# A change to a kernel

A Trainium2 kernel in Tile for eight cores. Each change is traced through the code before it is run; then its result is given, and at the end why.

## The inputs

From the reference program:

~~~python
D_MODEL = 1024
BATCH = 1
SEQ = 512
DEPTH = 1
CHUNK = 64
CONV_WIDTH = 31
CONV_DIM = D_MODEL
RWKV_DIM = D_MODEL
RWKV_HEAD = 64
RWKV_HEADS = RWKV_DIM // RWKV_HEAD
DECAY_LORA = 64
AAA_LORA = 64
GATE_LORA = 128
D_FF = 4 * D_MODEL
N_BRANCH = 2
RMS_EPS = 1e-6
LN_EPS = 1e-5
GN_EPS = 64e-5
RWKV_COLS = 3 * RWKV_DIM + DECAY_LORA + AAA_LORA + GATE_LORA
IN_COLS = 2 * CONV_DIM + RWKV_COLS + N_BRANCH * D_MODEL
kernel_name = 'hybrid_conformer_rwkv7_adaln_block'
_first_inputs = setup_float32
_narrow_inputs = setup_float32
~~~

The reference program's inputs, by name, type and shape, before any split over the cores:

~~~text
x: bfloat16 [1, 512, 1024]
c: bfloat16 [1, 1024]
w_ada: bfloat16 [1, 1024, 6144]
b_ada: bfloat16 [1, 6144]
g_norm1: bfloat16 [1, 1024]
w_in: bfloat16 [1, 1024, 7424]
conv_w: bfloat16 [1, 31, 1024]
conv_b: bfloat16 [1, 1024]
conv_ln_g: bfloat16 [1, 1024]
conv_ln_b: bfloat16 [1, 1024]
w_conv_pw: bfloat16 [1, 1024, 1024]
b_conv_pw: bfloat16 [1, 1024]
rwkv_mix: bfloat16 [1, 3328]
rwkv_w0: bfloat16 [1, 1024]
rwkv_w2: bfloat16 [1, 64, 1024]
rwkv_a0: bfloat16 [1, 1024]
rwkv_a2: bfloat16 [1, 64, 1024]
rwkv_g2: bfloat16 [1, 128, 1024]
rwkv_k_k: bfloat16 [1, 1024]
rwkv_k_a: bfloat16 [1, 1024]
rwkv_r_k: bfloat16 [1, 16, 64]
rwkv_gn_g: bfloat16 [1, 1024]
rwkv_gn_b: bfloat16 [1, 1024]
w_rwkv_o: bfloat16 [1, 1024, 1024]
w_out: bfloat16 [1, 1024, 1024]
g_norm2: bfloat16 [1, 1024]
w_ff1: bfloat16 [1, 1024, 4096]
w_ff2: bfloat16 [1, 4096, 1024]
g_final: bfloat16 [1024]
~~~

## The kernel

This version passes the check below. Parts that the changes do not touch are left out, as marked.

~~~python
import math
import numpy as np
import ml_dtypes
from concourse import mybir
import concourse.bass as bass
BF = mybir.dt.bfloat16
F32 = mybir.dt.float32
ACT = mybir.ActivationFunctionType
ALU = mybir.AluOpType
GROUPS = [list(range(8))]
A_DEC = math.exp(-0.5)
def input_shard_spec():
    ax = ("core_a", "core_b", "hbm")
    return {
        "conv_w": (None, None, ax),
        "conv_b": (None, ax),
        "rwkv_w0": (None, ax),
        "rwkv_w2": (None, None, ax),
        "rwkv_a0": (None, ax),
        "rwkv_a2": (None, None, ax),
        "rwkv_g2": (None, None, ax),
        "rwkv_k_k": (None, ax),
# ... lines 23 to 29 left out
def _consts():
# ... lines 31 to 44 left out
    parts = {
# ... lines 46 to 57 left out
        "mD": sl * b16,
        "i64": (pp == f64).astype(np.float32),
    }
    off, cols, arrs = {}, 0, []
    for k, v in parts.items():
        off[k] = (cols, v.shape[1])
        cols += v.shape[1]
        arrs.append(v)
    return off, np.concatenate(arrs, 1).astype(ml_dtypes.bfloat16)
def kernel(tc, ins, outs):
    E = mybir.EngineType
    with tc.sbuf_pool(name="sb", bufs=1) as sb, tc.psum_pool(name="ps", bufs=1) as psp:
        stages = _body(tc, ins, outs, sb, psp)
        full, base = {E.PE, E.SP, E.Activation, E.DVE}, {E.PE, E.SP}
        for engines in (full, full, base, base):
            with tc.manual_schedule(engines=engines):
                next(stages, None)
def _body(tc, ins, outs, sb, psp):
    from concourse.kernels.custom_comms import mesh
    nc = tc.nc
    ins = {k: v[:] for k, v in ins.items()}
    out = outs[0]
    off, carr = _consts()
    cdram = nc.inline_tensor(carr, name="kconsts")
    V, S, G, PE, SP = nc.vector, nc.scalar, nc.gpsimd, nc.tensor, nc.sync
    SYNC = mybir.DependencyInfo(mybir.DependencyClass.Sync, mybir.DependencyReason.DATA)
    I32 = mybir.dt.int32
    cnt = [0]
    def T(shape, dt=BF, name=None, tag=None, bufs=None):
        if tag is None:
            return sb.tile(shape, dt, name=name)
        return sb.tile(shape, dt, name=name, tag=tag, bufs=bufs or 1)
    def P(tag, shape, dt=F32, bufs=None):
        cnt[0] += 1
        return psp.tile(shape, dt, tag=tag, name=f"{tag}{cnt[0]}", bufs=bufs)
    def PA(shape, dt=F32):
        return P("A", shape, dt, bufs=3)
    def PB(shape, dt=F32):
        return P("B", shape, dt, bufs=5)
    def gate(dma, after):
        tc.add_manual_dep(dma.ins, after.ins.name, SYNC, reason="gate")
        return dma
    RK = 0.375 ** 0.5
    def rsq(va, y, t):
        V.tensor_scalar(y.bitcast(I32), va.bitcast(I32), -0.5, 1594420397.0, ALU.mult, ALU.add)
        V.tensor_tensor(t, y, y, ALU.mult)
        V.tensor_tensor(t, t, va, ALU.mult)
        V.scalar_tensor_tensor(t, t, -2.0431732493, t, ALU.add, ALU.mult)
        V.scalar_tensor_tensor(y, t, 1.8761839244, y, ALU.add, ALU.mult)
    x_t = T([128, 4, 1024], BF, "x_t", "s_x")
    def ldx(eng, a):
        eng.dma_start(out=x_t[:, a, :], in_=ins["x"][0][a * 128:(a + 1) * 128, :])
    crow = T([8, 128], BF, "crow")
    idt = T([128, 128], BF, "idt")
    K = T([128, carr.shape[1]], BF, "K")
    wrm = T([128, 1], F32, "wrm")
    V.memset(wrm[:], 0.0)
    S.activation(wrm[:], wrm[:], ACT.Exp)
    ldx(SP, 0)
    SP.dma_start(out=crow[:], in_=ins["c"][0].rearrange("(r f) -> r f", f=128))
    SP.dma_start(out=idt[:], in_=cdram[:, 0:128])
    ldx(SP, 2)
    ldx(S, 1)
    ldx(S, 3)
    pidS = SP.partition_id()
    ada1 = T([128, 8, 256], BF, "ada1", "s_ada1")
    SP.dma_start(out=ada1[:], in_=ins["w_ada"][0][:, bass.ds(pidS * 256, 256)].rearrange("(k p) c -> p k c", p=128))
    xo = T([64, 1024], BF, "xo")
    SP.dma_start(out=xo[:], in_=ins["x"][0][bass.ds(pidS * 64, 64), :])
    SP.dma_start(out=K[:], in_=cdram[:])
    ident = idt[:]
    def C(name, n=None):
        o, w = off[name]
        v = K[:, o:o + w]
        if n is not None:
            v = v.unsqueeze(1).to_broadcast([128, n, w])
        return v
    ones = T([128, 512], BF, "ones")
    V.memset(ones[:], 1.0)
    R1 = T([12, 128], BF, "R1")
    SP.dma_start(out=R1[0:3, :], in_=ins["rwkv_mix"][0, 0:3072].rearrange("(r f) -> r f", f=1024)[:, bass.ds(pidS * 128, 128)])
    SP.dma_start(out=R1[3:5, :], in_=ins["rwkv_mix"][0, 3072:3328].rearrange("(r f) -> r f", f=128))
    w2a2 = T([128, 128], BF, "w2a2")
    SP.dma_start(out=w2a2[0:64, :], in_=ins["rwkv_w2"][0])
    SP.dma_start(out=w2a2[64:128, :], in_=ins["rwkv_a2"][0])
    R2 = T([96, 128], BF, "R2")
    Rc = T([32, 128], BF, "Rc")
    V.memset(Rc[:], 0.0)
    cw = ins["conv_w"][0]
    SP.dma_start(out=Rc[0:15, :].rearrange("j (two c) -> j two c", two=2), in_=cw[0:30, 0:64].rearrange("(j two) c -> j two c", two=2))
    SP.dma_start(out=Rc[15:16, 0:64], in_=cw[30:31, 0:64])
    SP.dma_start(out=Rc[16:31, 64:128], in_=cw[0:30, 64:128].rearrange("(j two) c -> j two c", two=2)[:, 0, :])
    SP.dma_start(out=Rc[16:31, 0:64], in_=cw[0:30, 64:128].rearrange("(j two) c -> j two c", two=2)[:, 1, :])
    SP.dma_start(out=Rc[31:32, 64:128], in_=cw[30:31, 64:128])
    g2 = T([128, 128], BF, "g2")
    SP.dma_start(out=g2[:], in_=ins["rwkv_g2"][0])
    G.dma_start(out=R2[0:48, :], in_=ins["b_ada"][0].rearrange("(r f) -> r f", f=128))
    G.dma_start(out=R2[48:56, :], in_=ins["g_norm1"][0].rearrange("(r f) -> r f", f=128))
    w0r = T([1, 128], BF, "w0r")
    for i, nm in enumerate(["rwkv_a0", "rwkv_k_k", "rwkv_k_a"]):
        G.dma_start(out=R1[5 + i:6 + i, :], in_=ins[nm])
    G.dma_start(out=w0r[:], in_=ins["rwkv_w0"])
    G.dma_start(out=R1[8:9, :], in_=ins["rwkv_r_k"].rearrange("a h j -> a (h j)"))
    G.dma_start(out=R1[9:10, :], in_=ins["rwkv_gn_g"])
    G.dma_start(out=R1[10:11, :], in_=ins["rwkv_gn_b"])
    G.dma_start(out=R1[11:12, :], in_=ins["conv_b"])
    ss1 = T([128, 5], F32, "ss1")
    V.memset(ss1[:], 1024.0)
    sqd = T([128, 2, 1024], BF, "sqd", "s_dg")
    def sq_act(a):
        S.activation(sqd[:, 0, :], x_t[:, a, :], ACT.Square, accum_out=ss1[:, a:a + 1])
    sq_act(0)
    sq_act(2)
    pc = PA([128, 8], BF)
    PE.transpose(pc[:], crow[:], idt[0:8, 0:8])
    ccol = T([128, 8], F32, "ccol")
    ce = T([128, 8], F32, "ce")
    sc = T([128, 8], BF, "sc")
    V.tensor_copy(ccol[:], pc[:])
    V.tensor_scalar(ce[:], ccol[:], -1.0, 80.0, ALU.mult, ALU.min)
    S.activation(ce[:], ce[:], ACT.Exp)
    V.scalar_tensor_tensor(sqd[:, 1, :], x_t[:, 1, :], 1.0, x_t[:, 1, :], ALU.mult, ALU.mult, accum_out=ss1[:, 1:2])
    V.tensor_scalar(ce[:], ce[:], 1.0, None, ALU.add)
    V.reciprocal(ce[:], ce[:])
    V.tensor_tensor(sc[:], ccol[:], ce[:], ALU.mult)
    sq_act(3)
    def warm(n):
        pw = PB([128, 512])
        for _ in range(n):
            PE.matmul(pw[:], lhsT=ones[:, 0:128], rhs=ones[:], start=True, stop=True)
    warm(6)
    pm = PA([128, 2])
    for q in range(2):
        for k in range(8):
            PE.matmul(pm[:, q:q + 1], lhsT=ada1[:, k, q * 128:(q + 1) * 128], rhs=sc[:, k:k + 1], start=k == 0, stop=k == 7)
    mod1 = T([128, 2], F32, "mod1")
    i_mod1 = V.tensor_copy(mod1[:], pm[:])
    mg1 = T([128, 8, 2], F32, "mg1")
    mesh.tile_mesh_allgather_device(tc, mg1[:], mod1[:], "R p f -> S p R f", replica_groups=GROUPS)
    V.scalar_tensor_tensor(sqd[0:64, 1, :], xo[:], 1.0, xo[:], ALU.mult, ALU.mult, accum_out=ss1[0:64, 4:5])
    p2 = PA([128, 56], BF)
    PE.transpose(p2[:], R2[0:56, :], idt[0:56, 0:56])
    col2 = T([128, 96], F32, "col2")
    wt = {}
    wgrp = [T([128, 4, 8, 128], BF, f"wg{i}", f"s_w{i}") for i in range(2)]
    wslot = {"k": (0, 0), "r": (0, 1), "v": (0, 2), "za": (0, 3), "zb": (1, 0), "gc": (1, 1), "gr": (1, 2)}
    def load_w(name, off_c):
        g_, i_ = wslot[name]
        t = wgrp[g_][:, i_]
        src = ins["w_in"][0][:, bass.ds(pidS * 128 + off_c, 128)]
        wt[name] = t
        return SP.dma_start(out=t, in_=src.rearrange("(k p) c -> p k c", p=128))
    t = T([128, 8, 256], BF, "w_lora", "s_lora")
    gate(SP.dma_start(out=t[:], in_=ins["w_in"][0][:, 5120:5376].rearrange("(k p) c -> p k c", p=128)), i_mod1)
    wt["wa"], wt["g"] = t[:, :, 0:128], t[:, :, 128:256]
    load_w("k", 3072)
    load_w("r", 2048)
    va1 = T([128, 5], F32, "va1")
    rs1 = T([128, 5], F32, "rs1")
    tn1 = T([128, 5], F32, "tn1")
    V.tensor_scalar(va1[:], ss1[:], RK / 1024, RK * 1e-6, ALU.mult, ALU.add)
    rsq(va1[:], rs1[:], tn1[:])
    xs = T([128, 4, 1024], BF, "xs", "s_xs")
    xso = T([64, 1024], BF, "xso", "s_l")
    S.activation(xso[:], xo[:], ACT.Copy, scale=rs1[0:64, 4:5])
    for a in range(3):
        V.tensor_scalar(xs[:, a, :], x_t[:, a, :], rs1[:, a:a + 1], None, ALU.mult)
    S.activation(xs[:, 3, :], x_t[:, 3, :], ACT.Copy, scale=rs1[:, 3:4])
    V.tensor_copy(col2[:, 0:56], p2[:])
    warm(3)
    pxs = [PB([128, 2, 512], BF) for _ in range(4)]
    pho = [PA([128, 4, 64], BF) for _ in range(2)]
    def trx(a):
        for k in range(8):
            PE.transpose(pxs[k // 2][:, k % 2, a * 128:(a + 1) * 128], xs[:, a, k * 128:(k + 1) * 128], ident)
    trx(0)
    for k in range(8):
        PE.transpose(pho[k // 4][:, k % 4, :], xso[:, k * 128:(k + 1) * 128], idt[0:64, 0:64])
    for a in range(1, 4):
        trx(a)
    md = T([128, 48], F32, "md")
    V.tensor_tensor(md[:, 0:16], mg1[:].rearrange("p a b -> p (a b)"), col2[:, 0:16], ALU.add)
    s1 = T([128, 8], F32, "s1")
    V.scalar_tensor_tensor(s1[:], md[:, 8:16], 1.0, col2[:, 48:56], ALU.add, ALU.mult)
    ho = T([128, 8, 64], BF, "ho", "b14")
    def mod_evac(e, dst, src, k):
        if e:
            S.activation(dst, src, ACT.Identity, bias=md[:, k:k + 1], scale=s1[:, k:k + 1])
        else:
            V.tensor_scalar(dst, src, s1[:, k:k + 1], md[:, k:k + 1], ALU.mult, ALU.add)
    for k in range(8):
        mod_evac(k // 4, ho[:, k, :], pho[k // 4][:, k % 4, :], k)
    plo = PA([128, 2, 64])
    for j, nm in enumerate(("wa", "g")):
        for k in range(8):
            PE.matmul(plo[:, j, :], lhsT=wt[nm][:, k, :], rhs=ho[:, k, :], start=k == 0, stop=k == 7)
    hT = T([128, 8, 512], BF, "hT", "s_hT")
    KORD = [2, 0, 3, 6, 1, 7, 4, 5]
    def hev(k):
        mod_evac(1 - k // 2 % 2, hT[:, k, :], pxs[k // 2][:, k % 2, :], k)
    for k in (2, 0, 3, 1):
        hev(k)
    lo = T([128, 2, 64], BF, "lo")
    i_lo = V.tensor_copy(lo[:], plo[:])
    lall = T([128, 2, 8, 64], BF, "lall", "s_l")
    mesh.tile_mesh_allgather_device(tc, lall[:], lo[:], "R p a f -> S p a R f", replica_groups=GROUPS, stream="l")
# ... lines 264 to 268 left out
    V.tensor_copy(col1[:], p1[:])
    pcl = PA([128, 32], BF)
    PE.transpose(pcl[:], Rc[:], idt[0:32, 0:32])
    colc = T([128, 32], F32, "colc")
    V.tensor_copy(colc[:], pcl[:])
    i64t = C("i64")
    dg = T([128, 2, 16, 64], BF, "dg", "s_dg")
    last = [i_lo]
    for nm, o_ in (("zb", 1024), ("v", 4096), ("za", 0), ("gc", 5376), ("gr", 6400)):
        gate(load_w(nm, o_), last[0])
    pre = T([128, 16], F32, "pre")
    V.tensor_scalar(pre[:, 5:10], col1[:, 0:5], -1.0, 1.0, ALU.mult, ALU.add)
    V.tensor_scalar(pre[:, 0:1], col1[:, 5:6], 0.5, None, ALU.mult)
    V.tensor_scalar(pre[:, 2:3], col1[:, 6:7], -1.0, None, ALU.mult)
    V.tensor_scalar(pre[:, 3:4], col1[:, 7:8], 0.5, None, ALU.mult)
    V.tensor_scalar(pre[:, 4:5], col1[:, 7:8], -0.5, 1.0, ALU.mult, ALU.add)
    ha0, nkk, hka, ika = pre[:, 0:1], pre[:, 2:3], pre[:, 3:4], pre[:, 4:5]
    rkc, gng, gnb, c_cb = [col1[:, i:i + 1] for i in range(8, 12)]
    mixc = {n: col1[:, i:i + 1] for i, n in enumerate(["r", "k", "v", "wa", "g"])}
    omix = {n: pre[:, 5 + i:6 + i] for i, n in enumerate(["r", "k", "v", "wa", "g"])}
    yield
    queue = []
    def fill(n):
        while n > 0 and queue:
            kind, f = queue.pop(0)
            f()
            if kind:
                n -= 1
    def need(key):
        while key not in st:
            assert queue, key
            kind, f = queue.pop(0)
            f()
    def pmm(p, name, k):
        kk = KORD[k]
        PE.matmul(p[:], lhsT=wt[name][:, kk, :], rhs=hT[:, kk, :], start=k == 0, stop=k == 7)
    def proj(name, alloc=PB):
        p = alloc([128, 512])
        for k in range(8):
            pmm(p, name, k)
        return p
    def sm_a(name, p, u):
        S.activation(u[:], p[:], ACT.Copy, scale=omix[name])
    def sm_b(name, p, u):
        V.scalar_tensor_tensor(u[:, 1:512], p[:, 0:511], mixc[name], u[:, 1:512], ALU.mult, ALU.add)
    def shift_mix(name, p):
        u = T([128, 512], BF, "u_" + name, {"wa": "b10", "g": "b11"}.get(name))
        sm_a(name, p, u)
        sm_b(name, p, u)
        return u
    st = {}
    def q_proj(name):
        def mk(k):
            def f():
                if k == 0:
                    st["p" + name] = PA([128, 512])
                pmm(st["p" + name], name, k)
            return f
        for k in range(8):
            queue.append((1, mk(k)))
    def q_op(f):
        queue.append((0, f))
    u_r = T([128, 512], BF, "u_r")
    u_v = T([128, 512], BF, "u_v")
    tz = T([128, 512], BF, "tz", "b12")
    def o_sm(nm, u):
        def f():
            sm_a(nm, st["p" + nm], u)
            sm_b(nm, st["p" + nm], u)
            st["u_" + nm] = 1
        return f
    def o_tz():
        S.activation(tz[:], st["pzb"][:], ACT.Tanh, scale=0.5)
    q_proj("r")
    q_proj("zb")
    q_op(o_sm("r", u_r))
    q_op(o_tz)
    q_proj("v")
    q_op(o_sm("v", u_v))
    p_k = proj("k")
    u_wa = T([128, 512], BF, "u_wa", "b10")
    wa_raw = lall[:, 0].rearrange("p r f -> p (r f)")
    g_raw = lall[:, 1].rearrange("p r f -> p (r f)")
    i_ua = V.tensor_scalar(u_wa[:], wa_raw, omix["wa"], None, ALU.mult)
    V.scalar_tensor_tensor(u_wa[:, 1:512], wa_raw[:, 0:511], mixc["wa"], u_wa[:, 1:512], ALU.mult, ALU.add)
    for i in range(2):
        for j in range(16):
            gate(G.tensor_scalar(dg[:, i, j, :], i64t, colc[:, 16 * i + j:16 * i + j + 1], 1.0, ALU.mult, ALU.mult), i_ua)
    tw = T([64, 512], BF, "tw", "b0")
    S.activation(tw[:], u_wa[0:64, :], ACT.Tanh)
    fill(2)
    pa_ = PB([128, 512])
    PE.matmul(pa_[:], lhsT=w2a2[64:128, :], rhs=u_wa[64:128, :], start=True, stop=True)
# ... lines 362 to 373 left out
    S.activation(tha[:], pa_[:], ACT.Tanh, bias=ha0, scale=0.5)
    fill(6)
    pcc = [PB([128, 4, 65]) for _ in range(2)]
    for i in range(2):
# ... lines 378 to 399 left out
    def tok_bcast(p, src, blocks):
        for b in blocks:
            for h in range(2):
                PE.matmul(p[h * 64:h * 64 + 64, (b - blocks[0]) * 128:(b - blocks[0] + 1) * 128], lhsT=src[:, b, h:h + 1].to_broadcast([128, 64]), rhs=ident, start=True, stop=True)
    fill(3)
    prr = PB([128, 512])
    tok_bcast(prr, rrb, range(4))
    AR = T([128, 8, 2, 64], BF, "AR")
    def c3(t_):
        return t_[:].rearrange("p (n t) -> p n t", t=64)
    V.tensor_tensor(AR[:, :, 0, :], c3(kneg), Ep[:, :, 0:64], ALU.mult)
    V.tensor_tensor(ab[:], prr[:], ab[:], ALU.mult)
    bh = T([128, 512], BF, "bh")
    V.tensor_tensor(c3(bh), c3(ab), Em[:], ALU.mult)
    dd = T([128, 8], F32, "dd")
    V.memset(dd[:, 7:8], 1.0)
# ... lines 416 to 419 left out
    V.tensor_tensor(dd[:, 0:3], dd[:, 0:3], pcc[0][:, 1:4, 0], ALU.subtract)
    V.tensor_tensor(dd[:, 4:7], dd[:, 4:7], pcc[1][:, 1:4, 0], ALU.subtract)
    S.activation(dd[:, 0:7], dd[:, 0:7], ACT.Exp, scale=-A_DEC)
    fill(5)
    big = {}
    R3 = T([40, 128], BF, "R3")
    for i, nm in enumerate(["g_norm2", "conv_ln_g", "conv_ln_b", "b_conv_pw"]):
        SP.dma_start(out=R3[8 * i:8 + 8 * i, :], in_=ins[nm][0].rearrange("(r f) -> r f", f=128))
    SP.dma_start(out=R3[32:40, :], in_=ins["g_final"].rearrange("(r f) -> r f", f=128))
    hist = []
    def paced(dma):
        if len(hist) >= 2:
            gate(dma, hist[-2])
        hist.append(dma)
    def load_big(nm):
        t = T([128, 8, 1024], BF, nm, "s_pw" if nm == "w_conv_pw" else None)
        for q_ in range(4):
            paced(SP.dma_start(out=t[:, q_ * 2:q_ * 2 + 2, :], in_=ins[nm][0][q_ * 256:(q_ + 1) * 256, :].rearrange("(k p) c -> p k c", p=128)))
        big[nm] = t
    load_big("w_conv_pw")
    load_big("w_rwkv_o")
    ada2 = T([128, 8, 512], BF, "ada2", "s_ada2")
    for q_ in range(2):
        paced(SP.dma_start(out=ada2[:, q_ * 4:q_ * 4 + 4, :], in_=ins["w_ada"][0][q_ * 512:(q_ + 1) * 512, bass.ds(pidS * 512 + 2048, 512)].rearrange("(k p) c -> p k c", p=128)))
    load_big("w_out")
    def blk(n):
        return n // 2, (n % 2) * 64
    RA, Lp = [], []
    for h in range(2):
        hs = slice(h * 64, h * 64 + 64)
        t = PB([128, 4, 64])
        for n in range(8):
            b, o = blk(n)
            PE.matmul(t[o:o + 64, b, :], lhsT=bh[hs, n * 64:n * 64 + 64], rhs=AR[hs, n, 0, :], start=True, stop=True)
        RA.append(t)
        t = PB([128, 4, 64])
        for n in range(8):
            b, o = blk(n)
            PE.matmul(t[o:o + 64, b, :], lhsT=AR[hs, n, 0, :], rhs=bh[hs, n * 64:n * 64 + 64], start=True, stop=True)
        Lp.append(t)
    DT, D, Lr, ET32, ET64, Z, X = [], [], [], [], [], [], []
    for h in range(2):
        for lst, nm, src, mk in ((DT, "DT", RA, "mDT"), (D, "D", Lp, "mD")):
            t = T([128, 4, 64], BF, f"{nm}{h}")
            V.tensor_tensor(t[:], src[h][:], C(mk, 4), ALU.mult)
            lst.append(t)
        t = T([128, 4, 64], BF, f"Lr{h}")
        S.copy(t[:], RA[h][:])
        Lr.append(t)
    fill(3)
    yield
    for h in range(2):
        t = T([128, 4, 64], BF, f"Z1{h}")
        G.tensor_tensor(t[:], DT[h][:], C("i64", 4), ALU.add)
        Z.append(t)
    for nm, lst in (("mE32T", ET32), ("mE64T", ET64)):
        for h in range(2):
            t = T([128, 4, 64], BF, f"{nm}{h}")
            G.tensor_tensor(t[:], Lr[h][:], C(nm, 4), ALU.mult)
            lst.append(t)
    def smm(dst, l, r, eye=None):
        for b in range(4):
            for o in (0, 64):
                if eye is not None:
                    PE.matmul(dst[o:o + 64, b, :], lhsT=eye[o:o + 64, b, :], rhs=i64t[o:o + 64, :], start=True, stop=False)
                PE.matmul(dst[o:o + 64, b, :], lhsT=l[o:o + 64, b, :], rhs=r[o:o + 64, b, :], start=eye is None, stop=True)
    def evac(e, dst, src):
        if e == 0:
            V.tensor_copy(dst, src)
        else:
            S.copy(dst, src)
    step = [0]
    def hop(copies, adds, between=None, bal=False):
        step[0] += 1
        res, pend = [], []
        for h in range(2):
            cs, as_ = copies(h), adds(h)
            pc_ = pa2 = None
            if cs:
                pc_ = PB([128, len(cs), 4, 64])
                for j, (l, r, e) in enumerate(cs):
                    smm(pc_[:, j], l, r, e)
            if as_:
                pa2 = PB([128, len(as_), 4, 64])
                for j, (l, r, z) in enumerate(as_):
                    smm(pa2[:, j], l, r)
            out_ = []
            if cs:
                t = T([128, len(cs), 4, 64], BF, f"ic{step[0]}_{h}", f"ic{h}", 3)
                evac(h if bal else 1, t[:], pc_[:])
                out_ += [t[:, j] for j in range(len(cs))]
            if as_:
                t = T([128, len(as_), 4, 64], BF, f"ia{step[0]}_{h}", f"ia{h}", 3)
                for j, (l, r, z) in enumerate(as_):
                    V.tensor_tensor(t[:, j], pa2[:, j], z[:], ALU.add)
                out_ += [t[:, j] for j in range(len(as_))]
            res.append(out_)
        if between:
            between()
        return res
    AV = T([128, 4, 2, 128], BF, "AV")
    bT = T([128, 4, 128], BF, "bT")
    kT = T([128, 4, 128], BF, "kT")
    vT = T([128, 4, 128], BF, "vT")
    kf = T([128, 512], BF, "kf", "b4")
    kp_ = T([128, 512], BF, "kp_")
    kh = T([128, 512], BF, "kh")
    KM, LMr = [None, None], [None, None]
    def aux_k():
        V.tensor_scalar(kf[:], tha[:], hka, ika, ALU.mult, ALU.add)
        V.tensor_tensor(kp_[:], u_k[:], kf[:], ALU.mult)
        V.tensor_tensor(c3(kh), c3(kp_), Em[:], ALU.mult)
    def aux_r():
        need("u_r")
        V.tensor_tensor(AR[:, :, 1, :], c3(u_r), Ep[:, :, 1:65], ALU.mult)
    def aux_AV():
        pt = PB([128, 4, 128], BF)
        for n in range(8):
            b, o = blk(n)
            PE.transpose(pt[o:o + 64, b, :], AR[:, n, 0, :], ident)
        S.copy(AV[:, :, :, 0:64], pt[:].rearrange("p b (h j) -> p b h j", h=2))
    def aux_T(dst, src):
        pt = PB([128, 4, 128], BF)
        for b in range(4):
            PE.transpose(pt[:, b, :], src[:, b * 128:(b + 1) * 128], ident)
        S.copy(dst[:], pt[:])
    def aux_vT():
        need("u_v")
        pt = PB([128, 4, 128])
        for b in range(4):
            PE.matmul(pt[:, b, :], lhsT=u_v[:, b * 128:(b + 1) * 128], rhs=C("cen"), start=True, stop=True)
        S.copy(vT[:], pt[:])
    def aux_KM(h):
        hs = slice(h * 64, h * 64 + 64)
        t = PB([128, 4, 128])
        for n in range(8):
            b, o = blk(n)
            PE.matmul(t[o:o + 64, b, :], lhsT=kh[hs, n * 64:n * 64 + 64], rhs=AR[hs, n, :, :], start=True, stop=True)
        km = T([128, 4, 128], BF, f"KM{h}")
        mk = K[:, off["su"][0]:off["su"][0] + 128].unsqueeze(1).to_broadcast([128, 4, 128])
        V.tensor_tensor(km[:], t[:], mk, ALU.mult)
        KM[h] = km
    def aux_LM(h):
        hs = slice(h * 64, h * 64 + 64)
        t = PB([128, 4, 64])
        for n in range(8):
            b, o = blk(n)
            PE.matmul(t[o:o + 64, b, :], lhsT=bh[hs, n * 64:n * 64 + 64], rhs=AR[hs, n, 1, :], start=True, stop=True)
        km = T([128, 4, 64], BF, f"LM{h}")
        V.tensor_tensor(km[:], t[:], C("incl", 4), ALU.mult)
        LMr[h] = km
    def aux_pl():
        pl = PB([128, 4, 2, 64])
        for h in range(2):
            for n in range(8):
                b, o = blk(n)
                PE.matmul(pl[o:o + 64, b, h, :], lhsT=KM[h][o:o + 64, b, 0:64], rhs=vT[o:o + 64, b, h * 64:h * 64 + 64], start=True, stop=True)
        S.copy(AV[:, :, :, 64:128], pl[:])
    Zp = [T([128, 544], BF, f"zp{i}") for i in range(2)]
    for i in range(2):
# ... lines 580 to 588 left out
    def o_zc():
        V.tensor_scalar(tz[:], tz[:], 0.5, 0.5, ALU.mult, ALU.add)
        V.tensor_tensor(Zp[0][0:64, 30:542], st["pza"][0:64, :], tz[0:64, :], ALU.mult)
        V.tensor_tensor(Zp[1][64:128, 30:542], st["pza"][64:128, :], tz[64:128, :], ALU.mult)
    def o_zs():
        V.tensor_copy(Zp[0][64:128, 0:542], Zp[0][0:64, 1:543])
        S.copy(Zp[1][0:64, 0:542], Zp[1][64:128, 1:543])
    def q_conv(j0, j1):
        def mk(j):
            def f():
                if j == 0:
                    st["pcv"] = PA([128, 512])
                for i in range(2):
                    PE.matmul(st["pcv"][i * 64:i * 64 + 64, :], lhsT=dg[:, i, j, :], rhs=Zp[i][:, 2 * j:2 * j + 512], start=j == 0, stop=j == 15)
            return f
        for j in range(j0, j1):
            queue.append((1, mk(j)))
    def o_cv():
        S.activation(snz, st["pcv"][:].rearrange("p (d t) -> p d t", t=64), ACT.Identity, bias=c_cb)
        mesh.tile_mesh_alltoall_device(tc, rcz, snz, replica_groups=GROUPS, stream="z")
    tts = {}
    def o_gate(i, nm):
        def f():
            tt = T([128, 512], BF, "t_" + nm)
            S.activation(tt[:], st["p" + nm][:], ACT.Tanh, scale=0.5)
            tts[nm] = tt
        return f
    def o_gate2(i, nm):
        def f():
            V.tensor_scalar(sng[:, :, i, :], tts[nm][:].rearrange("p (d t) -> p d t", t=64), 0.5, 0.5, ALU.mult, ALU.add)
            if i == 1:
                mesh.tile_mesh_alltoall_device(tc, rcg.rearrange("p r a t -> p r (a t)"), sng.rearrange("p r a t -> p r (a t)"), replica_groups=GROUPS, stream="g")
        return f
# ... lines 622 to 629 left out
    def o_g1():
        V.tensor_scalar(u_g[:], g_raw, omix["g"], None, ALU.mult)
        V.scalar_tensor_tensor(u_g[:, 1:512], g_raw[:, 0:511], mixc["g"], u_g[:, 1:512], ALU.mult, ALU.add)
    def o_g2():
        S.activation(tg[:], u_g[:], ACT.Tanh, scale=0.5)
        V.tensor_scalar(tg[:], tg[:], 0.5, 0.5, ALU.mult, ALU.add)
    def o_g3():
        st["pgg"] = PA([128, 512])
        PE.matmul(st["pgg"][:], lhsT=g2[:], rhs=tg[:], start=True, stop=True)
        V.tensor_tensor(rk[:], u_r[:], kp_[:], ALU.mult)
        V.tensor_scalar(brk[:], C("bo"), rkc, None, ALU.mult)
    def o_g4():
        S.copy(gg[:], st["pgg"][:])
        st["pbn"] = PA([128, 512])
        PE.matmul(st["pbn"][:], lhsT=brk[:], rhs=rk[:], start=True, stop=True)
        S.activation(G1[:], st["pgg"][:], ACT.Copy, scale=gng)
        st["G1"] = 1
    def o_g5():
        V.tensor_tensor(bon[:], st["pbn"][:], u_v[:], ALU.mult)
        V.scalar_tensor_tensor(B2[:], bon[:], gnb, gg[:], ALU.add, ALU.mult)
        st["B2"] = 1
    q_proj("za")
    q_op(o_zc)
    q_op(o_g1)
    q_op(o_zs)
    q_conv(0, 4)
    q_op(o_g2)
    q_conv(4, 8)
    q_op(o_g3)
    q_conv(8, 12)
    q_op(o_g4)
    q_conv(12, 16)
    q_op(o_g5)
    q_op(o_cv)
    q_proj("gc")
    q_op(o_gate(0, "gc"))
    q_proj("gr")
    q_op(o_gate2(0, "gc"))
    q_op(o_gate(1, "gr"))
    q_op(o_gate2(1, "gr"))
    aux_k()
    aux_r()
    def btw(n, *fs):
        def f():
            fill(n)
            for g_ in fs:
                g_()
        return f
    D2 = hop(lambda h: [(DT[h], D[h], None), (D[h], DT[h], None)], lambda h: [], btw(4), bal=True)
    q = hop(lambda h: [(D2[h][1], D2[h][0], None), (D2[h][0], D2[h][1], None)], lambda h: [(D2[h][0], Z[h], Z[h])], btw(4, aux_AV))
    q2 = hop(lambda h: [(q[h][1], q[h][0], None)], lambda h: [(q[h][0], q[h][2], q[h][2])], btw(4, lambda: aux_T(bT, bh)))
    q3 = hop(lambda h: [(q2[h][1], q2[h][0], q2[h][1])], lambda h: [(q2[h][0], q2[h][1], q2[h][1])], btw(4, lambda: aux_T(kT, kh)))
    aux_KM(0)
    f32_ = hop(lambda h: [(ET32[h], q3[h][0], None)], lambda h: [], btw(4, aux_vT), bal=True)
    aux_KM(1)
    q4 = hop(lambda h: [], lambda h: [(q3[h][1], f32_[h][0], q3[h][0]), (f32_[h][0], q3[h][1], q3[h][1])], btw(4))
    aux_pl()
    f64_ = hop(lambda h: [(ET64[h], q4[h][0], None)], lambda h: [], btw(4), bal=True)
    aux_LM(0)
    zf = hop(lambda h: [], lambda h: [(f64_[h][0], q4[h][1], q4[h][1])], btw(4))
    aux_LM(1)
    ZF = [zf[h][0] for h in range(2)]
    WU = []
    pwu = []
    for h in range(2):
        t = PB([128, 4, 128])
        for n in range(8):
            b, o = blk(n)
            PE.matmul(t[o:o + 64, b, :], lhsT=ZF[h][o:o + 64, b, :], rhs=AV[o:o + 64, b, h, :], start=True, stop=True)
        w = T([128, 4, 128], BF, f"WU{h}")
        evac(h, w[:], t[:])
        WU.append(w)
    fill(3)
    Gm = T([128, 8, 64], BF, "Gm")
    Hs = T([128, 8, 64], F32, "Hs")
    Q = T([128, 8, 64], BF, "Q")
    Y1 = T([128, 8, 64], F32, "Y1")
    for par in range(2):
        o = par * 64
        t = PB([128, 4, 64])
        for b in range(4):
            for h in range(2):
                PE.matmul(t[h * 64:h * 64 + 64, b, :], lhsT=WU[h][o:o + 64, b, 0:64], rhs=bT[o:o + 64, b, h * 64:h * 64 + 64], start=True, stop=True)
        V.tensor_tensor(Gm[:, par::2, :], t[:], C("i64", 4), ALU.add)
        t = PB([128, 4, 64])
        for b in range(4):
            for h in range(2):
                hh = slice(h * 64, h * 64 + 64)
                PE.matmul(t[hh, b, :], lhsT=bT[o:o + 64, b, hh], rhs=WU[h][o:o + 64, b, 64:128], start=True, stop=False)
                PE.matmul(t[hh, b, :], lhsT=kT[o:o + 64, b, hh], rhs=vT[o:o + 64, b, hh], start=False, stop=True)
        V.tensor_tensor(Hs[:, par::2, :], t[:], dd[:, par::2].unsqueeze(2).to_broadcast([128, 4, 64]), ALU.mult)
    St = T([128, 8, 64], BF, "St")
    G.memset(St[:, 0, :], 0.0)
    V.tensor_copy(St[:, 1, :], Hs[:, 0, :])
    def qmm(par):
        o = par * 64
        t = PB([128, 4, 64])
        for b in range(4):
            for h in range(2):
                PE.matmul(t[h * 64:h * 64 + 64, b, :], lhsT=WU[h][o:o + 64, b, 0:64], rhs=LMr[h][o:o + 64, b, :], start=True, stop=True)
        return t
    def ymm(par):
        o = par * 64
        t = PB([128, 4, 64])
        for b in range(4):
            for h in range(2):
                hh = slice(h * 64, h * 64 + 64)
                PE.matmul(t[hh, b, :], lhsT=WU[h][o:o + 64, b, 64:128], rhs=LMr[h][o:o + 64, b, :], start=True, stop=False)
                PE.matmul(t[hh, b, :], lhsT=vT[o:o + 64, b, hh], rhs=KM[h][o:o + 64, b, 64:128], start=False, stop=True)
        return t
# ... lines 740 to 747 left out
    gb = T([128, 4, 2], BF, "gb")
    Y1f = Y1[:].rearrange("p n t -> p (n t)")
    def gn_a(n0, n1):
        cs = slice(n0 * 64, n1 * 64)
        w = (n1 - n0) * 64
        pY = PB([128, w])
        for n in range(n0, n1):
            for h in range(2):
                hh = slice(h * 64, h * 64 + 64)
                PE.matmul(pY[hh, (n - n0) * 64:(n - n0) * 64 + 64], lhsT=St[hh, n, :], rhs=Q[hh, n, :], start=True, stop=True)
        V.tensor_tensor(d_[:, cs], pY[:], Y1f[:, cs], ALU.add)
        S.activation(dsq[:, cs], d_[:, cs], ACT.Square)
    def gn_b(n0, n1):
        cs = slice(n0 * 64, n1 * 64)
        bs = range(n0 // 2, n1 // 2)
        pv = PB([128, len(bs), 2])
        for i, b in enumerate(bs):
            PE.matmul(pv[:, i, :], lhsT=dsq[:, b * 128:(b + 1) * 128], rhs=C("sel64"), start=True, stop=True)
        need("G1")
        V.tensor_tensor(dgm[:, cs], d_[:, cs], G1[:, cs], ALU.mult)
        s_ = slice(bs[0], bs[-1] + 1)
        V.tensor_scalar(gv[:, s_], pv[:], RK, RK * 64e-5, ALU.mult, ALU.add)
        rsq(gv[:, s_], gy[:, s_], gt[:, s_])
        V.tensor_copy(gb[:, s_], gy[:, s_])
    def gn_c(n0, n1):
        cs = slice(n0 * 64, n1 * 64)
        p = PB([128, (n1 - n0) * 64])
        tok_bcast(p, gb, range(n0 // 2, n1 // 2))
        V.tensor_tensor(dgm[:, cs], p[:], dgm[:, cs], ALU.mult)
        need("B2")
        V.tensor_tensor(y2[:, cs], dgm[:, cs], B2[:, cs], ALU.add)
    def bc8(col, n=8):
        return col.unsqueeze(2).to_broadcast([128, n, 64])
    def bct(row, n=8):
        return row.unsqueeze(1).to_broadcast([128, n, 64])
# ... lines 783 to 787 left out
    zs = T([128, 8, 64], BF, "zs", "b10")
    def do_mod2():
        pm2 = PA([128, 4])
        for q_ in range(4):
            for k in range(8):
                PE.matmul(pm2[:, q_:q_ + 1], lhsT=ada2[:, k, q_ * 128:(q_ + 1) * 128], rhs=sc[:, k:k + 1], start=k == 0, stop=k == 7)
        V.tensor_copy(mod2[:], pm2[:])
        mesh.tile_mesh_allgather_device(tc, mg2[:], mod2[:], "R p f -> S p R f", replica_groups=GROUPS, stream="m")
        p3 = PA([128, 40], BF)
        PE.transpose(p3[:], R3[:], idt[0:40, 0:40])
        V.tensor_copy(col2[:, 56:96], p3[:])
    def ln_a():
        pmn = PA([128, 64])
        for k in range(8):
            PE.matmul(pmn[:], lhsT=ones[:, 0:128], rhs=rcz[:, k, :], start=k == 0, stop=k == 7)
        V.tensor_scalar(mu[:], pmn[:], 1.0 / 1024, None, ALU.mult)
        V.tensor_tensor(dz[:], rcz, bct(mu[:]), ALU.subtract)
        S.activation(dzs[:], dz[:], ACT.Square)
    def ln_b():
        pvr = PA([128, 64])
        for k in range(8):
            PE.matmul(pvr[:], lhsT=ones[:, 0:128], rhs=dzs[:, k, :], start=k == 0, stop=k == 7)
        va = T([128, 64], F32, "va")
        V.tensor_scalar(va[:], pvr[:], RK / 1024, RK * 1e-5, ALU.mult, ALU.add)
        yr = T([128, 64], F32, "yr")
        tn = T([128, 64], F32, "tn")
        rsq(va[:], yr[:], tn[:])
        hz2 = T([128, 2, 8, 64], F32, "hz2", "s_lora")
        hz, tz2 = hz2[:, 0], hz2[:, 1]
        V.tensor_tensor(hz, dz[:], bct(yr[:]), ALU.mult)
        V.tensor_tensor(hz, hz, bc8(col2[:, 64:72]), ALU.mult)
        V.tensor_tensor(hz, hz, bc8(col2[:, 72:80]), ALU.add)
        S.activation(tz2, hz, ACT.Tanh, scale=0.5)
        V.scalar_tensor_tensor(zs[:], tz2, 1.0, hz, ALU.add, ALU.mult)
    for n in range(1, 7):
        t = PB([128, 64])
        for h in range(2):
            hh = slice(h * 64, h * 64 + 64)
            PE.matmul(t[hh, :], lhsT=Gm[hh, n, :], rhs=St[hh, n, :], start=True, stop=True)
        V.scalar_tensor_tensor(St[:, n + 1, :], t[:], dd[:, n:n + 1], Hs[:, n, :], ALU.mult, ALU.add)
        if n <= 2:
            par = n - 1
            tq = qmm(par)
            V.tensor_tensor(Q[:, par::2, :], tq[:], AR[:, par::2, 1, :], ALU.add)
            ty = ymm(par)
            S.copy(Y1[:, par::2, :], ty[:])
        elif n == 3:
            gn_a(0, 4)
        elif n == 4:
            gn_b(0, 4)
            do_mod2()
        elif n == 5:
            gn_c(0, 4)
        elif n == 6:
            ln_a()
        fill(1)
    gn_a(4, 8)
    fill(2)
    gn_b(4, 8)
    ln_b()
    fill(2)
    gn_c(4, 8)
    yield
    y2r = T([128, 8, 64], BF, "y2r", "b0")
    mesh.tile_mesh_alltoall_device(tc, y2r[:], y2s[:], replica_groups=GROUPS, stream="y")
    fill(100)
    def tokproj(w, act, o0, o1):
        p = PA([128, o1 - o0, 64])
        for o in range(o0, o1):
            for k in range(8):
                PE.matmul(p[:, o - o0, :], lhsT=w[:, k, o * 128:(o + 1) * 128], rhs=act[:, k, :], start=k == 0, stop=k == 7)
        return p
    pxo = PA([128, 8, 64], BF)
    for k in range(8):
        PE.transpose(pxo[:, k, :], xo[:, k * 128:(k + 1) * 128], idt[0:64, 0:64])
    xT = T([128, 8, 64], BF, "xT", "b1")
    S.copy(xT[:], pxo[:])
    ppw = tokproj(big["w_conv_pw"], zs, 0, 8)
    yc = T([128, 8, 64], BF, "yc")
# ... lines 867 to 890 left out
    for q_ in range(2):
        paced(SP.dma_start(out=ff1[:, q_ * 4:q_ * 4 + 4, :], in_=ins["w_ff1"][0][q_ * 512:(q_ + 1) * 512, :].rearrange("(k p) c -> p k c", p=128)))
    x1 = T([128, 8, 64], F32, "x1", "f0")
    sq2 = T([128, 8, 64], BF, "sq2", "b4")
# ... lines 895 to 910 left out
    x1b = T([128, 8, 64], BF, "x1b", "b6")
    S.copy(x1b[:], x1[:])
    v2 = T([128, 64], F32, "v2")
    r2 = T([128, 64], F32, "r2")
# ... lines 915 to 921 left out
    for srcc, dst in ((gate2b, g2bc), (gfinb, gfbc)):
        pb_ = PB([128, 4, 128])
        for k in range(8):
            hf = k // 4
            PE.matmul(pb_[hf * 64:hf * 64 + 64, k % 4, :], lhsT=srcc[:, k:k + 1].to_broadcast([128, 64]), rhs=ident, start=True, stop=True)
        S.copy(dst[:], pb_[:].rearrange("p a b -> p (a b)"))
    pfb = PB([128, 4])
    for f in range(4):
# ... lines 930 to 941 left out
    for i in range(2):
        for f in range(4):
            for k in range(4):
                i_mm = PE.matmul(pf4[f][:], lhsT=ff1[:, 4 * i + k, f * 128:(f + 1) * 128], rhs=hall[i][:, :, k, :], start=i == 0 and k == 0, stop=i == 1 and k == 3)
            if i == 0 and f == 1:
                for q_ in range(2):
                    gate(SP.dma_start(out=ff2[:, q_ * 2:q_ * 2 + 2, :], in_=ins["w_ff2"][0][q_ * 256:(q_ + 1) * 256, :].rearrange("(k p) c -> p k c", p=128)), i_mm)
                px1 = PB([128, 4, 128], BF)
                for k in range(8):
                    hf = k // 4
                    PE.transpose(px1[hf * 64:hf * 64 + 64, k % 4, :], x1b[:, k, :], ident)
                gate(V.tensor_copy(hsf[:], C("halfsum")), i_x1)
                V.tensor_copy(x1t[:], px1[:].rearrange("p a b -> p (a b)"))
            if i == 1:
# ... lines 956 to 958 left out
    PIECES = [(0, 256), (256, 128), (384, 128)]
# ... lines 960 to 964 left out
    def pv_(t_, c0, w):
        return t_[:, 8 * c0:8 * (c0 + w)].rearrange("p (d c) -> p d c", d=8)
    def ff2_mm(p, c0, w, d, f):
        for hf in range(2):
            PE.matmul(p[hf * 64:hf * 64 + 64, :], lhsT=hid[:, f, d * 64:d * 64 + 64],
                      rhs=ff2[:, f, hf * 512 + c0:hf * 512 + c0 + w], start=f == 0, stop=f == 3)
# ... lines 971 to 1011 left out
~~~

## The check

Each version is built for the chip and then run in the instruction-level simulator with its race detector on. The run must end, and the outputs must be finite and agree with the reference within bounds. A version can fail by a data race, a semaphore race, a deadlock, NaN or inf, wrong values, a read of memory that it has not written, or a refusal by the build. The simulator fills memory that was never written with NaN and refuses most reads of bytes that still belong to an earlier tile. Tile gives a tile its slot at its first write; tiles of one tag take their slots in the order in which the code first writes them, while other ready work may be reordered; a deadlock over slots is found when the kernel is built.

## Change 1, to the kernel above

~~~diff
--- before.py
+++ after.py
@@ -1,3 +1,4 @@
+import contextlib
 import math
 import numpy as np
 import ml_dtypes
@@ -69,9 +70,13 @@
     with tc.sbuf_pool(name="sb", bufs=1) as sb, tc.psum_pool(name="ps", bufs=1) as psp:
         stages = _body(tc, ins, outs, sb, psp)
         full, base = {E.PE, E.SP, E.Activation, E.DVE}, {E.PE, E.SP}
+        anchors = []
         for engines in (full, full, base, base):
-            with tc.manual_schedule(engines=engines):
-                next(stages, None)
+            with contextlib.ExitStack() as es:
+                es.enter_context(tc.manual_schedule(engines=engines))
+                for i in anchors:
+                    es.enter_context(tc.issue_after(i.ins))
+                anchors = next(stages, None) or []
 def _body(tc, ins, outs, sb, psp):
     from concourse.kernels.custom_comms import mesh
     nc = tc.nc
@@ -120,10 +125,10 @@
     ldx(S, 1)
     ldx(S, 3)
     pidS = SP.partition_id()
+    xo = T([64, 1024], BF, "xo")
+    SP.dma_start(out=xo[:], in_=ins["x"][0][bass.ds(pidS * 64, 64), :])
     ada1 = T([128, 8, 256], BF, "ada1", "s_ada1")
     SP.dma_start(out=ada1[:], in_=ins["w_ada"][0][:, bass.ds(pidS * 256, 256)].rearrange("(k p) c -> p k c", p=128))
-    xo = T([64, 1024], BF, "xo")
-    SP.dma_start(out=xo[:], in_=ins["x"][0][bass.ds(pidS * 64, 64), :])
     SP.dma_start(out=K[:], in_=cdram[:])
     ident = idt[:]
     def C(name, n=None):
@@ -167,7 +172,8 @@
     def sq_act(a):
         S.activation(sqd[:, 0, :], x_t[:, a, :], ACT.Square, accum_out=ss1[:, a:a + 1])
     sq_act(0)
-    sq_act(2)
+    sq_act(3)
+    V.scalar_tensor_tensor(sqd[:, 1, :], x_t[:, 1, :], 1.0, x_t[:, 1, :], ALU.mult, ALU.mult, accum_out=ss1[:, 1:2])
     pc = PA([128, 8], BF)
     PE.transpose(pc[:], crow[:], idt[0:8, 0:8])
     ccol = T([128, 8], F32, "ccol")
@@ -176,11 +182,11 @@
     V.tensor_copy(ccol[:], pc[:])
     V.tensor_scalar(ce[:], ccol[:], -1.0, 80.0, ALU.mult, ALU.min)
     S.activation(ce[:], ce[:], ACT.Exp)
-    V.scalar_tensor_tensor(sqd[:, 1, :], x_t[:, 1, :], 1.0, x_t[:, 1, :], ALU.mult, ALU.mult, accum_out=ss1[:, 1:2])
     V.tensor_scalar(ce[:], ce[:], 1.0, None, ALU.add)
     V.reciprocal(ce[:], ce[:])
     V.tensor_tensor(sc[:], ccol[:], ce[:], ALU.mult)
-    sq_act(3)
+    sq_act(2)
+    V.scalar_tensor_tensor(sqd[0:64, 1, :], xo[:], 1.0, xo[:], ALU.mult, ALU.mult, accum_out=ss1[0:64, 4:5])
     def warm(n):
         pw = PB([128, 512])
         for _ in range(n):
@@ -194,7 +200,6 @@
     i_mod1 = V.tensor_copy(mod1[:], pm[:])
     mg1 = T([128, 8, 2], F32, "mg1")
     mesh.tile_mesh_allgather_device(tc, mg1[:], mod1[:], "R p f -> S p R f", replica_groups=GROUPS)
-    V.scalar_tensor_tensor(sqd[0:64, 1, :], xo[:], 1.0, xo[:], ALU.mult, ALU.mult, accum_out=ss1[0:64, 4:5])
     p2 = PA([128, 56], BF)
     PE.transpose(p2[:], R2[0:56, :], idt[0:56, 0:56])
     col2 = T([128, 96], F32, "col2")
@@ -224,7 +229,7 @@
         V.tensor_scalar(xs[:, a, :], x_t[:, a, :], rs1[:, a:a + 1], None, ALU.mult)
     S.activation(xs[:, 3, :], x_t[:, 3, :], ACT.Copy, scale=rs1[:, 3:4])
     V.tensor_copy(col2[:, 0:56], p2[:])
-    warm(3)
+    warm(8)
     pxs = [PB([128, 2, 512], BF) for _ in range(4)]
     pho = [PA([128, 4, 64], BF) for _ in range(2)]
     def trx(a):
@@ -233,8 +238,8 @@
     trx(0)
     for k in range(8):
         PE.transpose(pho[k // 4][:, k % 4, :], xso[:, k * 128:(k + 1) * 128], idt[0:64, 0:64])
-    for a in range(1, 4):
-        trx(a)
+    trx(1)
+    trx(2)
     md = T([128, 48], F32, "md")
     V.tensor_tensor(md[:, 0:16], mg1[:].rearrange("p a b -> p (a b)"), col2[:, 0:16], ALU.add)
     s1 = T([128, 8], F32, "s1")
@@ -251,6 +256,7 @@
     for j, nm in enumerate(("wa", "g")):
         for k in range(8):
             PE.matmul(plo[:, j, :], lhsT=wt[nm][:, k, :], rhs=ho[:, k, :], start=k == 0, stop=k == 7)
+    trx(3)
     hT = T([128, 8, 512], BF, "hT", "s_hT")
     KORD = [2, 0, 3, 6, 1, 7, 4, 5]
     def hev(k):
@@ -275,7 +281,7 @@
     dg = T([128, 2, 16, 64], BF, "dg", "s_dg")
     last = [i_lo]
     for nm, o_ in (("zb", 1024), ("v", 4096), ("za", 0), ("gc", 5376), ("gr", 6400)):
-        gate(load_w(nm, o_), last[0])
+        i_ld = gate(load_w(nm, o_), i_lo)
     pre = T([128, 16], F32, "pre")
     V.tensor_scalar(pre[:, 5:10], col1[:, 0:5], -1.0, 1.0, ALU.mult, ALU.add)
     V.tensor_scalar(pre[:, 0:1], col1[:, 5:6], 0.5, None, ALU.mult)
@@ -286,7 +292,7 @@
     rkc, gng, gnb, c_cb = [col1[:, i:i + 1] for i in range(8, 12)]
     mixc = {n: col1[:, i:i + 1] for i, n in enumerate(["r", "k", "v", "wa", "g"])}
     omix = {n: pre[:, 5 + i:6 + i] for i, n in enumerate(["r", "k", "v", "wa", "g"])}
-    yield
+    yield [i_ld]
     queue = []
     def fill(n):
         while n > 0 and queue:
@@ -343,8 +349,6 @@
     q_proj("zb")
     q_op(o_sm("r", u_r))
     q_op(o_tz)
-    q_proj("v")
-    q_op(o_sm("v", u_v))
     p_k = proj("k")
     u_wa = T([128, 512], BF, "u_wa", "b10")
     wa_raw = lall[:, 0].rearrange("p r f -> p (r f)")
@@ -426,7 +430,7 @@
     for i, nm in enumerate(["g_norm2", "conv_ln_g", "conv_ln_b", "b_conv_pw"]):
         SP.dma_start(out=R3[8 * i:8 + 8 * i, :], in_=ins[nm][0].rearrange("(r f) -> r f", f=128))
     SP.dma_start(out=R3[32:40, :], in_=ins["g_final"].rearrange("(r f) -> r f", f=128))
-    hist = []
+    hist = [i_ld]
     def paced(dma):
         if len(hist) >= 2:
             gate(dma, hist[-2])
@@ -464,14 +468,14 @@
             V.tensor_tensor(t[:], src[h][:], C(mk, 4), ALU.mult)
             lst.append(t)
         t = T([128, 4, 64], BF, f"Lr{h}")
-        S.copy(t[:], RA[h][:])
+        i_Lr = S.copy(t[:], RA[h][:])
         Lr.append(t)
-    fill(3)
-    yield
     for h in range(2):
         t = T([128, 4, 64], BF, f"Z1{h}")
-        G.tensor_tensor(t[:], DT[h][:], C("i64", 4), ALU.add)
+        i_Z = V.tensor_tensor(t[:], DT[h][:], C("i64", 4), ALU.add)
         Z.append(t)
+    fill(4)
+    yield [i_Lr, i_Z]
     for nm, lst in (("mE32T", ET32), ("mE64T", ET64)):
         for h in range(2):
             t = T([128, 4, 64], BF, f"{nm}{h}")
@@ -650,8 +654,10 @@
         st["B2"] = 1
     q_proj("za")
     q_op(o_zc)
+    q_proj("v")
+    q_op(o_zs)
+    q_op(o_sm("v", u_v))
     q_op(o_g1)
-    q_op(o_zs)
     q_conv(0, 4)
     q_op(o_g2)
     q_conv(4, 8)
@@ -675,18 +681,18 @@
             for g_ in fs:
                 g_()
         return f
-    D2 = hop(lambda h: [(DT[h], D[h], None), (D[h], DT[h], None)], lambda h: [], btw(4), bal=True)
-    q = hop(lambda h: [(D2[h][1], D2[h][0], None), (D2[h][0], D2[h][1], None)], lambda h: [(D2[h][0], Z[h], Z[h])], btw(4, aux_AV))
-    q2 = hop(lambda h: [(q[h][1], q[h][0], None)], lambda h: [(q[h][0], q[h][2], q[h][2])], btw(4, lambda: aux_T(bT, bh)))
-    q3 = hop(lambda h: [(q2[h][1], q2[h][0], q2[h][1])], lambda h: [(q2[h][0], q2[h][1], q2[h][1])], btw(4, lambda: aux_T(kT, kh)))
+    D2 = hop(lambda h: [(DT[h], D[h], None), (D[h], DT[h], None)], lambda h: [], btw(3), bal=True)
+    q = hop(lambda h: [(D2[h][1], D2[h][0], None), (D2[h][0], D2[h][1], None)], lambda h: [(D2[h][0], Z[h], Z[h])], btw(3, aux_AV))
+    q2 = hop(lambda h: [(q[h][1], q[h][0], None)], lambda h: [(q[h][0], q[h][2], q[h][2])], btw(3, lambda: aux_T(bT, bh)))
+    q3 = hop(lambda h: [(q2[h][1], q2[h][0], q2[h][1])], lambda h: [(q2[h][0], q2[h][1], q2[h][1])], btw(3, lambda: aux_T(kT, kh)))
     aux_KM(0)
-    f32_ = hop(lambda h: [(ET32[h], q3[h][0], None)], lambda h: [], btw(4, aux_vT), bal=True)
+    f32_ = hop(lambda h: [(ET32[h], q3[h][0], None)], lambda h: [], btw(3, aux_vT), bal=True)
     aux_KM(1)
-    q4 = hop(lambda h: [], lambda h: [(q3[h][1], f32_[h][0], q3[h][0]), (f32_[h][0], q3[h][1], q3[h][1])], btw(4))
+    q4 = hop(lambda h: [], lambda h: [(q3[h][1], f32_[h][0], q3[h][0]), (f32_[h][0], q3[h][1], q3[h][1])], btw(3))
     aux_pl()
-    f64_ = hop(lambda h: [(ET64[h], q4[h][0], None)], lambda h: [], btw(4), bal=True)
+    f64_ = hop(lambda h: [(ET64[h], q4[h][0], None)], lambda h: [], btw(3), bal=True)
     aux_LM(0)
-    zf = hop(lambda h: [], lambda h: [(f64_[h][0], q4[h][1], q4[h][1])], btw(4))
+    zf = hop(lambda h: [], lambda h: [(f64_[h][0], q4[h][1], q4[h][1])], btw(3))
     aux_LM(1)
     ZF = [zf[h][0] for h in range(2)]
     WU = []
@@ -819,33 +825,30 @@
         V.tensor_tensor(hz, hz, bc8(col2[:, 72:80]), ALU.add)
         S.activation(tz2, hz, ACT.Tanh, scale=0.5)
         V.scalar_tensor_tensor(zs[:], tz2, 1.0, hz, ALU.add, ALU.mult)
+    for par in range(2):
+        tq = qmm(par)
+        V.tensor_tensor(Q[:, par::2, :], tq[:], AR[:, par::2, 1, :], ALU.add)
+        ty = ymm(par)
+        S.copy(Y1[:, par::2, :], ty[:])
     for n in range(1, 7):
         t = PB([128, 64])
         for h in range(2):
             hh = slice(h * 64, h * 64 + 64)
             PE.matmul(t[hh, :], lhsT=Gm[hh, n, :], rhs=St[hh, n, :], start=True, stop=True)
         V.scalar_tensor_tensor(St[:, n + 1, :], t[:], dd[:, n:n + 1], Hs[:, n, :], ALU.mult, ALU.add)
-        if n <= 2:
-            par = n - 1
-            tq = qmm(par)
-            V.tensor_tensor(Q[:, par::2, :], tq[:], AR[:, par::2, 1, :], ALU.add)
-            ty = ymm(par)
-            S.copy(Y1[:, par::2, :], ty[:])
+        if n == 2:
+            do_mod2()
         elif n == 3:
             gn_a(0, 4)
-        elif n == 4:
+            ln_a()
+        elif n == 5:
             gn_b(0, 4)
-            do_mod2()
-        elif n == 5:
-            gn_c(0, 4)
-        elif n == 6:
-            ln_a()
-        fill(1)
     gn_a(4, 8)
-    fill(2)
+    gn_c(0, 4)
+    ln_b()
+    fill(3)
     gn_b(4, 8)
-    ln_b()
-    fill(2)
+    fill(4)
     gn_c(4, 8)
     yield
     y2r = T([128, 8, 64], BF, "y2r", "b0")
~~~

### Trace

1. The hunks, in the diff's order.
- `contextlib` import and the driver: each stage now enters `tc.issue_after(i.ins)` for the anchors that the stage before yielded.
- The `xo` load moves ahead of `ada1`, both on SP.
- `sq_act(3)` and `sq_act(2)` swap. The x_t[1] square and the `xo` square move earlier on Vector. They touch `sqd` and `ss1`.
- `warm(3)` becomes `warm(8)` (tag B).
- `trx(3)` moves behind the `plo` matmuls (tags B and A).
- Weight-load gates name `i_lo`; `i_ld` is the last load and is yielded. `hist` starts with it.
- `q_proj("v")` and its `o_sm` leave the stage-two queue and go behind `o_zc` in stage three.
- `Z1` moves into stage two, on Vector instead of GpSimd. `fill(3)` becomes `fill(4)`. `i_Lr` and `i_Z` are yielded.
- All eight `btw(4...)` become `btw(3...)`.
- `qmm`/`ymm` leave the recurrence loop. `do_mod2` moves to n=2, `ln_a` to n=3, `gn_b(0, 4)` to n=5, `gn_c(0, 4)` behind the loop. `fill(1)` per trip disappears, and the tail fills change.

2. Driver. `next(stages, None) or []` turns a bare yield into an empty list. `i_ld` is what `gate` returns, the DMA, so `.ins` exists, as it does for `i_Lr` and `i_Z`. Each edge runs from a later instruction to one traced in the stage before, so it points backward in program order. No cycle arises from these edges.

3. `xo` and the squares. `xo` is loaded by `SP.dma_start(out=xo[:], ...)` and its square still follows in the code. `ss1` is set by `V.memset(ss1[:], 1024.0)` first, and each of columns 0 to 3 is then filled by one accumulator output; rows 0:64 of column 4 come from `xo`. All of these precede `V.tensor_scalar(va1[:], ss1[:], ...)`. `sqd` is scratch: ScalarE uses index 0 and Vector index 1. Both inputs of the moved Vector ops start at partition 0, so the two-quadrant hazard on the Vector page of the Trainium skill is not met.

4. `warm(8)` and `trx(3)`. `warm` still takes one B tile, whatever n is, and the four `pxs` tiles take four more: five slots. Each `trx(a)` writes a separate 128-column piece of every `pxs` tile. Could PE wait on itself? `plo` waits for `ho`, which Vector and ScalarE make from `pho` and `md`. The `pho` transposes were issued before that, and nothing there needs `trx(3)`. The `hev` calls come after `trx(3)` in the code. That closes it.

5. `Z1` on Vector. `V.tensor_tensor(t[:], DT[h][:], C("i64", 4), ALU.add)` has SBUF bf16 operands starting at partition 0, and `DT[h]` is written just above. It is legal.

6. The queue, stage two. It now receives r (8 counted items), zb (8), then `o_sm("r")` and `o_tz`. The printed fills of that stage are 2+6+3+5+4 = 20. `fill` stops when `queue` is empty, so all 16 items and both ops are gone by the yield. Fills in the left-out lines of stage two cannot raise the count above 16, because za and the rest are appended only in stage three. Before the change the queue also held v there.

7. The queue, stage three. The counted items up to `q_op(o_cv)` are za 8, v 8 and conv 4+4+4+4: 32. `o_cv` is popped only by a fill or need that goes on past item 32. The question is whether that happens before the moved `ln_a` at n=3.
- D2, q, q2, q3 and f32_: five `fill(3)`, 15 items: za 8 (`o_zc` popped on the way) and v 0..6.
- `aux_vT` then runs `need("u_v")`, which pops v 7, `o_zs` and `o_sm("v")`: 16 items.
- q4, f64_ and zf: nine more, so conv 0..8, with `o_g1`, `o_g2` and `o_g3` popped: 25 items.
- `fill(3)` after `WU`: conv 9..11: 28 items. `o_g4` heads the queue.

8. The recurrence loop. n=1 has no fill. n=2 runs `do_mod2()`, which pops nothing. n=3 runs `gn_a(0, 4)`, which has no `need`, and then `ln_a()`. Four conv items, `o_g4`, `o_g5` and `o_cv` are still queued. Yet `ln_a` traces `PE.matmul(pmn[:], lhsT=ones[:, 0:128], rhs=rcz[:, k, :], ...)` and `V.tensor_tensor(dz[:], rcz, bct(mu[:]), ALU.subtract)`.

9. Who writes `rcz`? The printed writer is `mesh.tile_mesh_alltoall_device(tc, rcz, snz, ...)` inside `o_cv`. After the loop, `gn_a(4, 8)` pops nothing. n=5 has `need("G1")`, which pops `o_g4` only. `gn_c(0, 4)` has `need("B2")`, which pops conv 12..15 and `o_g5`. `ln_b()` follows, and only then does `fill(3)` pop `o_cv`. The exchange is therefore traced after both `ln_a` and `ln_b`.

10. Could left-out lines supply the missing pops? At least five counted requests would be needed between `aux_k()` and n=3. The only gaps there are 740 to 747, ahead of `gb`, and 783 to 787, ahead of `zs`. Both stand where `d_`, `dsq`, `dgm`, `gv`, `gy`, `gt`, `mu`, `dz` and `dzs`, used nearby but not printed, have to be made. They cannot be read. Before the change, the eight `fill(4)`, `fill(3)` and five `fill(1)` ahead of n=6 gave 40 pops. At most 5 left-over v items (24 minus the printed 19) plus 24 had to go, so `o_cv` was traced in time without any hidden fill.

11. What the early read means. Dependencies follow the order in which the code records accesses, so the later exchange becomes a write after these reads and cannot feed them. The definition of `rcz` is left out. If it is a fresh tile, its bytes have no writer before the read. If it shares a slot with something older, they are another tile's bytes. A refusal over a tile that has no slot is possible too.

12. Slots of tag A around this point. `pcv` is held until `o_cv` and `pgg` until `o_g4`; `pm2`, `p3` and `pmn` follow one another through the third slot. `pm2` is freed by `V.tensor_copy(mod2[:], pm2[:])`, and `p3` by its copy. `pbn` comes after `pmn`, whose reader is the `mu` op. No circular wait shows.

13. The other moves. `qmm` and `ymm` need `LMr`, `KM`, `WU`, `vT` and `AR[..., 1, :]`, all written earlier. `Q` and `Y1` are then complete before `gn_a(0, 4)`, which reads `St` 0..3; `St[:, n + 1]` at n=3 has given index 4. `gn_c(0, 4)` follows `gn_b(0, 4)`. These hold.

14. Weighing. The one fault found is `ln_a` reading `rcz` with four conv steps and `o_cv` still queued. It is fixed by the trace order and so occurs on every schedule. The forecast is a read of bytes not yet written by the exchange; a slot deadlock at build or NaN are the lesser alternatives.

Verdict before the run: it reads memory that it has not written, or goes out of bounds (chance of passing: 7 in 100).

### Result

The version read memory that it had not written, or went out of bounds.

~~~text
concourse.bass_interp.WorkerFailure: Worker process crashed during simulation: 1 (exit code 1), 2 (exit code 1), 3 (exit code 1), 4 (exit code 1), 5 (exit code 1), 6 (exit code 1), 7 (exit code 1), 8 (exit code 1)
Worker 1 raised RuntimeError: Attempt to read data for sbuf tensor exb_602 (id: 92) accessed memory that's potentially conflicting with
- x_t_102 (line 94, id: 6)
(The other workers' errors are in this exception's `raised`, and on stderr.)
~~~

## Trying a fix

Steps 7 to 9 found it: `ln_a` reads `rcz` with conv 12..15 and `o_cv` still queued. `exb_602` is likely the left-out tile behind `rcz`, on bytes last owned by `x_t_102`. Worker 1 names both; the other workers' errors are not shown.

~~~diff
--- before.py
+++ after.py
@@ -611,4 +611,5 @@
         S.activation(snz, st["pcv"][:].rearrange("p (d t) -> p d t", t=64), ACT.Identity, bias=c_cb)
         mesh.tile_mesh_alltoall_device(tc, rcz, snz, replica_groups=GROUPS, stream="z")
+        st["cv"] = 1
     tts = {}
     def o_gate(i, nm):
@@ -831,4 +832,5 @@
         ty = ymm(par)
         S.copy(Y1[:, par::2, :], ty[:])
+    need("cv")
     for n in range(1, 7):
         t = PB([128, 64])
~~~

`need("cv")` pops `o_g4`, conv 12..15, `o_g5` and `o_cv` before the loop, so the exchange writes `rcz` before `ln_a` and `ln_b`, whatever the fills count. It also restores the old order of these items against `gn_a` and `do_mod2`. Tag A then holds `pcv`, `pgg` and `pbn`, three slots, all released by their readers. The main risk is a tile in the left-out lines whose slot depends on the later `gc` and `gr` items. Chance of passing: 76 in 100.

The patched version passed the check.

The run confirms that tracing `o_cv` ahead of the loop cures the read; the patched version was not run on a chip. It orders slightly earlier than needed: a `need` at the head of `ln_a` would also precede the read, and would leave conv 12..15, `o_g4` and `o_g5` traced after n=1 and n=2 instead of before n=1. The link from `exb` to `rcz`, and the slot risk, were guesses at left-out lines.

## Why change 1 failed

The rule comes from the code: work in `queue` is traced only when `fill` or `need` pops it, and a consumer traced first cannot wait for a producer traced later. Before the change, at most 5 + 24 = 29 counted items preceded `o_cv`, against 35 printed pops before the loop. A chip would be harmed (not run): by the code, the layer norm would take whatever bytes precede the exchange, likely old `x`.

The trace in hindsight. The forecast was right, and for the right cause; steps 7 to 9 decided it, and their counts hold when recounted. Step 10 could not exclude hidden pops in left-out lines; the failing run fits there being too few to reach `o_cv`. Step 11 left open whether the bytes were fresh or shared, with a refused slot as an alternative; the message settles it: another tile's bytes. Step 12's tag A reading also depended on unprinted allocations; the patched version passed, so no second fault showed there.

To carry over. When a change moves a consumer earlier or cuts `fill` counts around a deferred queue, count the pops up to the consumer against the items ahead of its producer. Where the count falls short, make sure that the producer is popped first, by a `need` on it or by enough `fill`.
